# A change to a kernel

A Trainium2 kernel in Tile. Each change is traced through the code before it is run; then its result is given, and at the end why.

## The inputs

From the reference program:

~~~python
D_MODEL = 1024
BATCH = 1
SEQ = 512
DEPTH = 2
N_META = 16
CHUNK = 128
NORM_EPS = 1e-6
SSD_HEADS = 4
SSD_HEAD_DIM = 64
SSD_WIDTH = SSD_HEADS * SSD_HEAD_DIM
SSD_GROUPS = 2
SSD_STATE = 128
SSD_CONV = 4
SSD_CONV_CH = SSD_WIDTH + 2 * SSD_GROUPS * SSD_STATE
SSD_IN = SSD_WIDTH + SSD_CONV_CH + SSD_HEADS
RWKV_HEADS = 4
RWKV_HEAD_DIM = 64
RWKV_WIDTH = RWKV_HEADS * RWKV_HEAD_DIM
RWKV_DECAY_RANK = 64
RWKV_A_RANK = 64
RWKV_GATE_RANK = 128
RWKV_IN = 3 * RWKV_WIDTH + RWKV_DECAY_RANK + RWKV_A_RANK + RWKV_GATE_RANK
RWKV_GN_EPS = 64e-5
LRU_BLOCKS = 4
LRU_BLOCK_DIM = 64
LRU_WIDTH = LRU_BLOCKS * LRU_BLOCK_DIM
LRU_CONV = 4
LRU_C = 8.0
LRU_IN = 2 * LRU_WIDTH
RET_HEADS = 4
RET_QK_DIM = 32
RET_V_DIM = 64
RET_WIDTH = RET_HEADS * RET_V_DIM
RET_IN = 2 * RET_HEADS * RET_QK_DIM + 2 * RET_WIDTH
RET_GN_EPS = 1e-5
ROPE_BASE = 10000.0
MIX_IN = SSD_IN + RWKV_IN + LRU_IN + RET_IN
MIX_WIDTH = SSD_WIDTH + RWKV_WIDTH + LRU_WIDTH + RET_WIDTH
~~~

The reference program's inputs, by name, type and shape:

~~~text
x: float32 [1, 512, 1024]
meta_tokens: float32 [16, 1024]
pre_mix_norm: float32 [2, 1024]
post_mix_norm: float32 [2, 1024]
pre_ffn_norm: float32 [2, 1024]
post_ffn_norm: float32 [2, 1024]
w_in: float32 [2, 1024, 3332]
w_out: float32 [2, 1024, 1024]
ssd_conv_w: float32 [2, 4, 768]
ssd_conv_b: float32 [2, 768]
ssd_dt_bias: float32 [2, 4]
ssd_a_log: float32 [2, 4]
ssd_d: float32 [2, 4]
ssd_norm_w: float32 [2, 256]
rwkv_mu: float32 [2, 1024]
rwkv_w0: float32 [2, 256]
rwkv_w2: float32 [2, 64, 256]
rwkv_a0: float32 [2, 256]
rwkv_a2: float32 [2, 64, 256]
rwkv_g2: float32 [2, 128, 256]
rwkv_k_k: float32 [2, 256]
rwkv_k_a: float32 [2, 256]
rwkv_r_k: float32 [2, 4, 64]
rwkv_ln_w: float32 [2, 256]
rwkv_ln_b: float32 [2, 256]
lru_conv_w: float32 [2, 4, 256]
lru_conv_b: float32 [2, 256]
lru_wa: float32 [2, 4, 64, 64]
lru_ba: float32 [2, 256]
lru_wx: float32 [2, 4, 64, 64]
lru_bx: float32 [2, 256]
lru_lambda: float32 [2, 256]
ret_gn_w: float32 [2, 256]
ffn_w_gate: float32 [2, 1024, 2816]
ffn_w_up: float32 [2, 1024, 2816]
ffn_w_down: float32 [2, 2816, 1024]
~~~

## The kernel

This version passes the check below. Parts that the changes do not touch are left out, as marked.

~~~python
from collections import deque
from contextlib import ExitStack
import numpy as np
import concourse.bass as bass
import concourse.tile as tile
from concourse import mybir
from concourse._compat import with_exitstack
F32 = mybir.dt.float32
F32R = mybir.dt.float32r
I32 = mybir.dt.int32
AF = mybir.ActivationFunctionType
ALU = mybir.AluOpType
AX = mybir.AxisListType
PSUM = bass.MemoryType.PSUM
D = 1024
KD = 8
T = 528
NMETA = 16
DEPTH = 2
FT = 22
HALF = ((0, 264), (264, 264))
CHUNKS = ((0, 128), (128, 128), (256, 128), (384, 128), (512, 16))
NORM_EPS = 1e-6
RWKV_GN_EPS = 64e-5
RET_GN_EPS = 1e-5
UW = 540
_RW, _LR, _RE = 1028, 2052, 2564
IN_TILES = {
    "lat": _RW + 768, "k0": _RW + 256, "r0": _RW, "v0": _RW + 512,
    "k1": _RW + 384, "r1": _RW + 128, "v1": _RW + 640, "glat": _RW + 896,
    "rq": _RE, "rk": _RE + 128, "rv0": _RE + 256, "rv1": _RE + 384,
    "x0": 256, "x1": 384, "B0": 512, "B1": 640, "C0": 768, "C1": 896,
    "lx0": _LR, "lg0": _LR + 256, "lx1": _LR + 128, "lg1": _LR + 384,
    "rg0": _RE + 512, "rg1": _RE + 640, "z0": 0, "z1": 128,
}
IN_ORDER = list(IN_TILES)
NU_IN = len(IN_ORDER)
UNITS = NU_IN + 8 + 2 * FT + FT
Y_ORDER = ["rwkv0", "rwkv1", "lru0", "lru1", "ret0", "ret1", "ssd0", "ssd1"]
COLS = {}
NCOL = 0
for _n, _c in (
    ("pre_mix", 8), ("post_mix", 8), ("pre_ffn", 8), ("post_ffn", 8),
    ("sconv", 24), ("sconv_b", 6), ("s_d", 2), ("s_nw", 2),
    ("mu", 8), ("w0", 2), ("a0", 2), ("k_k", 2), ("k_a", 2), ("r_k", 2), ("ln_w", 2), ("ln_b", 2),
    ("lconv", 8), ("lconv_b", 2), ("ba", 2), ("bx", 2), ("lam", 2), ("gn_w", 2),
    ("dtb", 4), ("alog", 4),
):
    COLS[_n] = (NCOL, _c)
    NCOL += _c
def constants():
    p = np.arange(128)
    out = {}
    out["ident"] = np.eye(128)
    blk = (p[:, None] // 64 == p[None, :] // 64).astype(np.float64)
    out["blk64"] = blk
    out["cent"] = np.eye(128) - blk / 64
    s, t = p[:, None] % 64, p[None, :] % 64
    strict, incl = (s < t).astype(np.float64)[:, :64], (s <= t).astype(np.float64)[:, :64]
    out["gmask"] = np.concatenate([incl, strict, strict, incl], axis=1)
    c = np.arange(32)
    row = p % 64
    for b in (8, 16, 32):
        m = (row[:, None] // (2 * b) == c[None, :] // b) & (row[:, None] % (2 * b) >= b)
        out[f"lev{b}"] = m.astype(np.float64)
    out["bm8"] = (row[:, None] // 8 == np.arange(64)[None, :] // 8).astype(np.float64)
    out["id8"] = (row[:, None] % 8 == np.arange(8)[None, :]).astype(np.float64)
    out["tri"] = (p[:, None] <= p[None, :]).astype(np.float64)
    out["trirev"] = (p[:, None] > p[None, :]).astype(np.float64)
    out["negm"] = np.where(p[:, None] <= p[None, :], 0.0, -1e30)
    reset = np.ones((128, T))
    reset[:, ::64] = 0.0
    lg = np.log1p(-np.exp2(-5.0 - np.arange(4)))
    sc = 32.0 ** -0.5
    rel = p[None, :] - p[:, None]
    dec = np.where(rel[:, None, :] >= 0, np.exp(np.maximum(rel, 0)[:, None, :] * lg[None, :, None]), 0.0) * sc
    out["decT"] = dec.reshape(128, 512)
    hd = p // 32
    out["qdec"] = np.exp((p[None, :] + 1) * lg[hd][:, None])
    out["kdec"] = np.exp((127 - p)[:, None] * lg[hd][None, :]) * sc
    out["rblk"] = (hd[:, None] == (np.arange(256) // 64)[None, :]).astype(np.float64)
    out["hmask"] = (hd[:, None] == np.arange(4)[None, :]).astype(np.float64)
    out["gC"] = np.exp(128 * lg[hd])[:, None]
    half = 16
    freqs = (np.float32(10000.0) ** (-np.arange(half, dtype=np.float32) / np.float32(half))).astype(np.float32)
    ang = (np.arange(T, dtype=np.float32)[None, :] * freqs[p % 16][:, None]).astype(np.float32).astype(np.float64)
    rope = np.stack([np.cos(ang), np.sin(ang) * np.where(p % 32 < 16, -1.0, 1.0)[:, None], reset], axis=1)
    off, n = {}, 0
    for k, v in out.items():
        off[k] = (n, v.shape[1])
        n += v.shape[1]
    return np.concatenate([np.asarray(v, np.float32) for v in out.values()], axis=1), off, np.asarray(rope, np.float32)
CONST, COFF, ROPE = constants()
@with_exitstack
def trunk(ctx, tc, hT, wstream, wdt, cols, lora, lruw, const, rope, out, dbg=None):
    nc = tc.nc
    V, S, G, PE = nc.vector, nc.scalar, nc.gpsimd, nc.tensor
    dbg = dbg or {}
    cpool = ctx.enter_context(tc.tile_pool(name="cpool", bufs=1))
    wraw = ctx.enter_context(tc.tile_pool(name="wraw", bufs=3))
    whl = ctx.enter_context(tc.tile_pool(name="whl", bufs=3))
    ap = ctx.enter_context(tc.tile_pool(name="ap", bufs=16))
    up = ctx.enter_context(tc.tile_pool(name="up", bufs=NU_SLOTS))
    small = ctx.enter_context(tc.tile_pool(name="small", bufs=2))
    dram = ctx.enter_context(tc.tile_pool(name="dram", bufs=1, space=bass.MemoryType.DRAM))
    psb = ctx.enter_context(tc.tile_pool(name="psb", bufs=3, space=PSUM))
    psr = ctx.enter_context(tc.tile_pool(name="psr", bufs=3, space=PSUM))
    psm = ctx.enter_context(tc.tile_pool(name="psm", bufs=2, space=PSUM))
    ident = cpool.tile([128, 128], F32, name="ident")
    cst = cpool.tile([128, CONST.shape[1] - 128], F32, name="cst")
    def C(name, a=0, b=None):
        o, w = COFF[name]
        return cst[:, o - 128 + a : o - 128 + (w if b is None else b)]
    blk64 = C("blk64")
    id64 = cpool.tile([128, 64], F32, name="id64")
    ones = cpool.tile([128, 128], F32, name="ones")
    V.memset(ones, 1.0)
    eps_c = cpool.tile([128, 1], F32, name="eps_c")
    V.memset(eps_c, NORM_EPS)
    uid = [0]
    def nm(s):
        uid[0] += 1
        return f"{s}_{uid[0]}"
    def mx(shape=(128, 512)):
        return psm.tile(list(shape), F32, tag="mx", name=nm("mx"))
    def mxr(shape=(128, 512)):
        return psr.tile(list(shape), F32, tag="r", name=nm("mr"))
    def U(name, dt=F32, w=T):
        t = up.tile([128, UW], dt, tag="u", name=nm(name))
        return t[:, :w]
    def stt(eng, out, in0, scalar, in1, op0, op1):
        eng.scalar_tensor_tensor(out=out, in0=in0, scalar=scalar, in1=in1, op0=op0, op1=op1)
    def tt(eng, out, in0, in1, op):
        eng.tensor_tensor(out=out, in0=in0, in1=in1, op=op)
    def ts(eng, out, in0, s1, s2, op0, op1):
        eng.tensor_scalar(out=out, in0=in0, scalar1=s1, scalar2=s2, op0=op0, op1=op1)
    def mul(eng, out, a, b):
        tt(eng, out, a, b, ALU.mult)
    def add(eng, out, a, b):
        tt(eng, out, a, b, ALU.add)
    def sub(eng, out, a, b):
        tt(eng, out, a, b, ALU.subtract)
    def behind(after):
        stack = ExitStack()
        for a in after:
            stack.enter_context(tc.issue_after(a.ins))
        return stack
    last_hilo = []
    def hilo(hi, lo, src):
        last_hilo[:] = (S.copy(out=hi, in_=src), V.tensor_tensor(out=lo, in0=src, in1=hi.bitcast(F32), op=ALU.subtract))
    def rsqrt_small(v, n, m):
        r = small.tile([128, 32], F32, tag="rs_r", name=nm("rs_r"))[:n, :m]
        t = small.tile([128, 32], F32, tag="rs_t", name=nm("rs_t"))[:n, :m]
        hm = small.tile([128, 32], F32, tag="rs_h", name=nm("rs_h"))[:n, :m]
        ts(V, r.bitcast(I32), v.bitcast(I32), -0.5, float(0x5F3759DF), ALU.mult, ALU.add)
        V.tensor_scalar(out=hm, in0=v, scalar1=-0.5, scalar2=None, op0=ALU.mult)
        for _ in range(3):
            mul(V, t, r, r)
            mul(V, t, t, hm)
            stt(V, r, t, 1.5, r, ALU.add, ALU.mult)
        return r
    def softplus_small(x, n, m):
        tl = lambda s: small.tile([128, 32], F32, tag="sp_" + s, name=nm("sp"))[:n, :m]
        e, y, y2, p = tl("e"), tl("y"), tl("y2"), tl("p")
        S.activation(out=e, in_=x, func=AF.Abs)
        S.activation(out=e, in_=e, func=AF.Exp, scale=-1.0)
        V.tensor_scalar(out=y, in0=e, scalar1=2.0, scalar2=None, op0=ALU.add)
        V.reciprocal(out=y, in_=y)
        mul(V, y, y, e)
        mul(V, y2, y, y)
        V.tensor_scalar(out=p, in0=y2, scalar1=1.0 / 17, scalar2=None, op0=ALU.mult)
        for d in (15, 13, 11, 9, 7, 5, 3):
            stt(V, p, p, 1.0 / d, y2, ALU.add, ALU.mult)
        stt(V, p, p, 1.0, y, ALU.add, ALU.mult)
        V.tensor_scalar(out=y, in0=x, scalar1=0.0, scalar2=None, op0=ALU.max)
        o = small.tile([128, 32], F32, tag="sp_o", name=nm("sp_o"))[:n, :m]
        stt(V, o, p, 2.0, y, ALU.mult, ALU.add)
        return o
    class Stream:
        LA = 2
        def __init__(self):
            self.raw, self.q, self.extra = {}, deque(), {}
            self.nd = self.ns = self.ng = 0
        def dma(self):
            if self.nd < DEPTH * UNITS:
                r = wraw.tile([128, 1024], F32, tag="raw", name=nm("raw"))
                nc.sync.dma_start(out=r, in_=wstream[self.nd])
                self.raw[self.nd] = r
                self.nd += 1
        def split(self, after=()):
            with behind(after):
                self._split()
        def _split(self):
# ... lines 194 to 200 left out
            hi = pool.tile([128, 8, 128], F32R, tag="whi", name=nm("whi"), bufs=bufs)
            lo = pool.tile([128, 8, 128], F32R, tag="wlo", name=nm("wlo"), bufs=bufs)
# ... lines 203 to 206 left out
        def get(self):
            while self.ns <= self.ng + self.LA and self.ns < DEPTH * UNITS:
                self.split()
            self.ng += 1
            return self.q.popleft()
    W = Stream()
    def rstd_bc(accs, n, keep=None, prior=None):
        m = 88 if n % 88 == 0 else 128
        nch = n // m
        pc = mx()
        for c in range(nch):
            for i, acc in enumerate(accs):
                PE.matmul(pc[:m, c : c + 1], lhsT=acc[:, m * c : m * c + m], rhs=ones[:, 0:1], start=i == 0, stop=i == len(accs) - 1)
        if keep is None:
            rc = small.tile([128, 4], F32, tag="rc", name=nm("rc"))[:m, :nch]
        else:
            rc = keep[:m, 0, :nch]
        ms = pc[:m, :nch]
        if prior is not None:
            mul(V, rc, ms, prior[:m, 1, :nch])
            ms = rc
        S.activation(out=rc, in_=ms, func=AF.Sqrt, scale=1.0 / D, bias=eps_c[:m])
        V.reciprocal(out=rc, in_=rc)
        if prior is not None:
            mul(V, rc, rc, prior[:m, 0, :nch])
        if keep is not None:
            mul(V, keep[:m, 1, :nch], rc, rc)
        pr = mx()
        for c in range(nch):
            PE.matmul(pr[:, m * c : m * c + m], lhsT=rc[:, c : c + 1].to_broadcast([m, 128]), rhs=ident[:m, :m], start=True, stop=True)
        return pr[:, :n]
    class SumSq:
        def __init__(self, n):
            self.n, self.acc, self.cnt = n, None, 0
        def add(self, srcs):
            sq = pair_tile("sq", self.n)
            if isinstance(srcs, (list, tuple)):
                for a, src in enumerate(srcs):
                    S.activation(out=sq[:, a, :], in_=src, func=AF.Square)
            else:
                self.last = S.activation(out=sq, in_=srcs, func=AF.Square)
            self.merge(sq)
        def merge(self, sq):
            sq = sq.rearrange("p a b -> p (a b)")
            if self.cnt == 0:
                self.acc = sq
            else:
                add(V, self.acc, self.acc, sq)
            self.cnt += 1
        def rstd(self, **kw):
            w = self.acc.shape[1]
            return rstd_bc([self.acc[:, a : a + self.n] for a in range(0, w, self.n)], self.n, **kw)
    def pair(name, n, where=None):
        if where is up:
            t = up.tile([128, UW], F32R, tag="u", name=nm(name))
        else:
            t = (where or ap).tile([128, 528], F32R, tag="act", name=nm(name))
        t = t[:, 0 : 2 * n].rearrange("p (a b) -> p a b", a=2)
        return t[:, 0, :], t[:, 1, :]
    def split_half(name, src, n, pool=None):
        hi, lo = pair(name, n, pool)
        hilo(hi, lo, src)
        return hi, lo
    def norm_half(hs, n, wcol, ss, first=False):
        r = ss.rstd()
        res = []
        for k in range(KD):
            if k % 2 == 0:
                t = pair_tile("hnf", n)
            stt(V, t[:, k % 2, :], hs[k // 2][:, k % 2, :], wcol[:, k : k + 1], r, ALU.mult, ALU.mult)
            res.append(split_half("hn", t[:, k % 2, :], n))
            if first and k in (3, 7):
                W.split(tuple(last_hilo))
        return res
    def scaled_parts(t, n, wcol, k):
        hi, lo = pair("hn", n)
        S.activation(out=hi, in_=t, func=AF.Copy, scale=wcol[:, k : k + 1])
        stt(V, lo, t, wcol[:, k : k + 1], hi.bitcast(F32), ALU.mult, ALU.subtract)
        return hi, lo
    def pair_tile(name, n):
        return U(name, w=2 * n).rearrange("p (a b) -> p a b", a=2)
    def load_h(src, s, n, engines=(nc.sync,), tile=pair_tile):
        hs = [tile("h", n) for _ in range(KD // 2)]
        for k, t in enumerate(hs):
            engines[k % len(engines)].dma_start(out=t, in_=src[:, 2 * k : 2 * k + 2, s : s + n])
        return hs
    def big(ps, wt, acts, first, last):
        m = len(wt)
        for i, ((whi, wlo), (ahi, alo)) in enumerate(zip(wt, acts)):
            PE.matmul(ps, lhsT=whi, rhs=ahi, start=first and i == 0, stop=False)
            PE.matmul(ps, lhsT=whi, rhs=alo, start=False, stop=False)
            PE.matmul(ps, lhsT=wlo, rhs=ahi, start=False, stop=last and i == m - 1)
    def bank(n, i=0):
        return (psb.tile([128, 512], F32, tag="big", name=nm("pb")) if i == 0 else mxr())[:, :n]
    def product(w, acts, n, i=0):
        ps = bank(n, i)
        big(ps, [(w[0][:, k, :], w[1][:, k, :]) for k in range(KD)], acts, True, True)
        return ps
    colt = []
    def P(l, name, a=0, b=None):
        o, w = COLS[name]
        return colt[l][:, o + a : o + (w if b is None else b)]
    h_first = [load_h(hT, *HALF[0], engines=(nc.sync,))]
    for l in range(DEPTH):
        colt.append(cpool.tile([128, NCOL], F32, name=f"cols{l}"))
# ... lines 312 to 320 left out
    def first_norm(i):
        ss = SumSq(HALF[i][1])
        for t in h_first[i]:
            ss.add(t)
        if i == 0:
            W.split((ss.last,))
        hn[i] = norm_half(h_first[i], HALF[i][1], P(0, "pre_mix"), ss, i == 0)
    warm = cpool.tile([128, 1], F32, name="warm")
    S.activation(out=warm, in_=eps_c, func=AF.Sqrt)
# ... lines 330 to 333 left out
    with behind(first_hilo):
        lam_in = cpool.tile([128, 4], F32, name="lam_in")
        for l in range(DEPTH):
            V.tensor_scalar(out=lam_in[:, 2 * l : 2 * l + 2], in0=P(l, "lam"), scalar1=-1.0, scalar2=None, op0=ALU.mult)
        sp8 = cpool.tile([128, 4], F32, name="sp8")
        V.tensor_scalar(out=sp8, in0=softplus_small(lam_in, 128, 4), scalar1=8.0, scalar2=None, op0=ALU.mult)
        nsp8 = cpool.tile([128, 4], F32, name="nsp8")
        V.tensor_scalar(out=nsp8, in0=sp8, scalar1=-1.0, scalar2=None, op0=ALU.mult)
        der = []
        for l in range(DEPTH):
            d = {}
            def tl(name, w):
                return cpool.tile([128, w], F32, name=f"{name}{l}")
# ... lines 347 to 355 left out
    def tok_stats(y, n, var, c, tag):
        sq = small.tile([128, 256], F32, tag=tag, name=nm("gn_sq"), bufs=1)[:n]
        S.activation(out=sq, in_=y, func=AF.Square)
        V.tensor_reduce(out=var[:n, c, :], in_=sq.rearrange("p (h e) -> p h e", h=4), axis=AX.X, op=ALU.add)
    def gn_scale(var, eps):
        f = var.rearrange("p a b -> p (a b)")
        ts(V, f, f, 1.0 / 64, eps, ALU.mult, ALU.add)
        return rsqrt_small(f, 128, 20)
    def layer(l, halves, second, y_out):
        d = der[l]
        Pl = lambda name, a=0, b=None: P(l, name, a, b)
        lctx = ExitStack()
        cp = lctx.enter_context(tc.tile_pool(name=f"mix{l}", bufs=1))
        def finish(name, yf):
            k = Y_ORDER.index(name)
            for i, (s, n) in enumerate(halves):
                y_out[i][k] = split_half("y", yf[:, s : s + n], n)
        def proj_half(w, i, evac, b=0):
            s, n = HALF[i]
            evac(product(w, hn[i], n, b), s, n)
        def proj(evac):
            w = W.get()
            for i in range(2):
                proj_half(w, i, evac)
        def copy_to(dst, func=AF.Copy):
            return lambda ps, s, n: S.activation(out=dst[:, s : s + n], in_=ps, func=func)
        spilled, live = {}, {}
        def spill(name, func=AF.Copy):
            t = U("sp_" + name)
            proj(copy_to(t, func))
            dst = dram.tile([128, T], F32, name=nm("spill"))
            nc.sync.dma_start(out=dst, in_=t)
            spilled[name] = dst
        def keep(name, func=AF.Copy):
            live[name] = U(name)
            proj(copy_to(live[name], func))
        def fetch(name):
            if name in live:
                return live[name]
            t = U(name + "f")
            nc.sync.dma_start(out=t, in_=spilled[name])
            return t
        mu_idx = {"r0": 0, "r1": 1, "k0": 2, "k1": 3, "v0": 4, "v1": 5, "lat": 6, "glat": 7}
        rw = {}
        lora_t = cp.tile([128, 512], F32, tag="lora", name=nm("lora"))
        with behind(first_hilo):
            nc.scalar.dma_start(out=lora_t, in_=lora[l])
        edge = cp.tile([128, 8], F32, tag="edge", name=nm("edge"))
# ... lines 404 to 408 left out
            def f(ps, s, n):
                tmp = rw["tmp"]()[:, 0 : n + 1]
                S.activation(out=tmp[:, 1 : n + 1], in_=ps, func=AF.Copy, scale=mu)
                if s == 0:
                    V.memset(tmp[:, 0:1], 0.0)
                    S.copy(out=edge[:, i : i + 1], in_=tmp[:, n : n + 1])
                else:
                    S.copy(out=tmp[:, 0:1], in_=edge[:, i : i + 1])
                stt(V, dst[:, s : s + n], ps, omu, tmp[:, 0:n], ALU.mult, ALU.add)
            return f
        def rwkv_lat():
            S.activation(out=rw["lat"][0:64], in_=rw["lat"][0:64], func=AF.Tanh)
        def rwkv_reset(pp):
            rw["reset"] = pp.tile([128, T], F32, tag="reset", name=nm("reset"), bufs=1)
            nc.scalar.dma_start(out=rw["reset"], in_=rope[:, 2])
        def slots(t, j, i0, i1):
            for c, i in ((0, i0), (1, i1)):
                yield (t[:, j, 0:4, c, i, :],
                       lambda x, c=c: x[:, 0:512].rearrange("p (a b c) -> p a b c", a=4, b=2)[:, :, c, :],
                       lambda x, o, c=c: x[:, 0:520].rearrange("p (a b c) -> p a b c", a=4, b=2)[:, :, c, o : o + 64])
            yield t[:, j, 4, 0, i0, 0:16], lambda x: x[:, 512:528], lambda x, o: x[:, 520 + o : 536 + o]
        def rwkv_decays(pp, js):
            lat = rw["lat"]
            for j in js:
                rw[f"ld{j}"], rw[f"a{j}"] = (pp.tile([128, UW], F32, tag="pre", name=nm(x))[:, :T] for x in ("ld", "a"))
                for s, n in HALF:
                    for rows, dst, b in ((slice(0, 64), rw[f"ld{j}"], "w0"), (slice(64, 128), rw[f"a{j}"], "a0")):
                        ps = mxr()[:, :n]
                        PE.matmul(ps, lhsT=lora_t[rows, 128 * j : 128 * j + 128], rhs=lat[rows, s : s + n], start=True, stop=True)
                        S.activation(out=dst[:, s : s + n], in_=ps, func=AF.Sigmoid, bias=Pl(b, j, j + 1))
        def rwkv_pre(j, pp):
            Up = lambda name, w=T: pp.tile([128, UW], F32, tag="pre", name=nm(name))[:, :w]
# ... lines 441 to 450 left out
            nr = small.tile([128, 12], F32, tag="kk_n", name=nm("kk_n"))[:88]
# ... lines 452 to 484 left out
        def rwkv_bonus(j):
            r, k, v = rw[f"r{j}"], rw[f"k{j}"], rw[f"v{j}"]
            stt(V, r, r, Pl("r_k", j, j + 1), k, ALU.mult, ALU.mult)
            bv_t[j] = cp.tile([128, T], F32, tag="bv", name=nm("bv"), bufs=2)
            for s, n in HALF:
                ps = mxr()[:, :n]
                PE.matmul(ps, lhsT=blk64, rhs=r[:, s : s + n], start=True, stop=True)
                mul(V, bv_t[j][:, s : s + n], ps, v[:, s : s + n])
            S.activation(out=bv_t[j], in_=bv_t[j], func=AF.Identity, bias=Pl("ln_b", j, j + 1))
        def token_major(cp, tag, n=5):
            t = cp.tile([128, n, 256], F32, tag=tag, name=nm("yc"))
            return [t[:, c, :] for c in range(n)]
        def rwkv_core(rp):
            core = lambda name, shape, bufs=1: rp.tile(shape, F32, tag="rc_" + name, name=nm(name), bufs=bufs)
            AR, BK, PC = rw["AR"], rw["BK"], rw["PC"]
# ... lines 500 to 502 left out
            var = cp.tile([128, 5, 4], F32, tag="rc_var", name=nm("var"))
# ... lines 504 to 511 left out
            for p in range(5):
# ... lines 513 to 526 left out
                RZ = core("RZ", [128, 2, 4, 128])
                BT = core("BT", [128, 2, 4, 64])
# ... lines 529 to 531 left out
                GM = []
# ... lines 533 to 613 left out
                QT = core("QT", [128, 2, 2, 64])
                GT = core("GT", [128, 2, 2, 64])
# ... lines 616 to 666 left out
                m = small.tile([128, 4], F32, tag="gn_m", name=nm("gn_m"))[:nt]
# ... lines 668 to 693 left out
        def conv(name, wname, bname, i):
            xp = U(name + "p", w=T + 3)
            V.memset(xp[:, 0:3], 0.0)
            proj(lambda ps, s, n: S.copy(out=xp[:, 3 + s : 3 + s + n], in_=ps))
            t = U(name + "c")
            w = Pl(wname, 4 * i, 4 * i + 4)
            S.activation(out=t, in_=xp[:, 0:T], func=AF.Identity, scale=w[:, 0:1], bias=Pl(bname, i, i + 1))
            for q in range(1, 4):
                stt(V, t, xp[:, q : q + T], w[:, q : q + 1], t, ALU.mult, ALU.add)
            return t
        def ssd_conv(name, i):
            t = conv(name, "sconv", "sconv_b", i)
            S.activation(out=t, in_=t, func=AF.Silu)
            sd[name] = t
        def ssd_dt(cp):
            w4 = cp.tile([128, KD, 4], F32, tag="wdt", name=nm("wdt"))
            w8 = cp.tile([128, KD, 8], F32R, tag="wdt8", name=nm("wdt8"))
# ... lines 711 to 713 left out
            raw = U("dtraw")[0:8]
            for i, (s, n) in enumerate(HALF):
                ps = mx()[0:8, :n]
                for k in range(KD):
                    for q in range(2):
                        PE.matmul(ps, lhsT=w8[:, k, :], rhs=hn[i][k][q], start=k == 0 and q == 0, stop=k == KD - 1 and q == 1)
                V.tensor_copy(raw[:, s : s + n], ps)
            pt = mx()
            for c, (t0, n) in enumerate(CHUNKS):
                PE.transpose(pt[:n, 8 * c : 8 * c + 8], raw[:, t0 : t0 + n], ident[0:8, 0:8])
            tl = lambda name, k=5: cp.tile([128, k, 4], F32, tag=name, name=nm(name))
            dt, lo = tl("dt"), tl("dtlo")
            V.memset(dt[:, 4, :], 0.0)
            V.memset(lo[:, 4, :], 0.0)
            for t, o in ((dt, 0), (lo, 4)):
                V.tensor_copy(t[:, 0:4, :], pt[:, 0:32].rearrange("p (a b) -> p a b", b=8)[:, :, o : o + 4])
                V.tensor_copy(t[0:16, 4, :], pt[0:16, 32 + o : 36 + o])
            add(V, dt, dt, lo)
            add(V, dt, dt, Pl("dtb").unsqueeze(1).to_broadcast([128, 5, 4]))
            f = lambda x: x.rearrange("p a b -> p (a b)")
            V.tensor_copy(f(dt), softplus_small(f(dt), 128, 20))
            dta = tl("dta")
            mul(V, dta, dt, d["A"].unsqueeze(1).to_broadcast([128, 5, 4]))
            pa = mx()
            PE.matmul(pa[:, 0:16], lhsT=C("tri"), rhs=f(dta)[:, 0:16], start=True, stop=True)
            PE.matmul(pa[0:16, 16:20], lhsT=C("tri")[0:16, 0:16], rhs=f(dta)[0:16, 16:20], start=True, stop=True)
# ... lines 740 to 749 left out
        def ssd_core(cp):
            core = lambda name, shape, bufs=1: cp.tile(shape, F32, tag="sc_" + name, name=nm(name), bufs=bufs)
            h4 = lambda x: x.rearrange("p (h e) -> p h e", h=4)
            St = None
            yf = [cp.tile([128, T], F32, tag="syf", name=nm("syf"), bufs=2) for _ in range(2)]
            for c, (t0, n) in enumerate(CHUNKS):
                tk = slice(t0, t0 + n)
                tail = c == 4
                pt = mx()
                for i, name in enumerate(("x0", "x1") if tail else ("x0", "x1", "B0", "B1")):
                    PE.transpose(pt[:n, 128 * i : 128 * i + 128], sd[name][:, tk], ident)
                xdt = core("xdt", [128, 4, 64])
                tt(V, xdt[:n], h4(pt[:n, 0:256]), sd["dt"][:n, c, :].unsqueeze(2).to_broadcast([n, 4, 64]), ALU.mult)
                if not tail:
                    Bt = core("Bt", [128, 256])
                    S.copy(out=Bt, in_=pt[:, 256:512])
                    xdd = core("xdd", [128, 4, 64])
                    tt(G, xdd, xdt, sd["dec"][:, c, :].unsqueeze(2).to_broadcast([128, 4, 64]), ALU.mult)
                pb = mx()
                for h in range(4):
                    PE.matmul(pb[:, 128 * h : 128 * h + n], lhsT=sd["dta"][:n, c, h : h + 1].to_broadcast([n, 128]),
                              rhs=C("tri")[:n, :n], start=True, stop=True)
                pc = mx()
                for g in range(2):
                    PE.matmul(pc[:n, 128 * g : 128 * g + n], lhsT=sd[f"B{g}"][:, tk], rhs=sd[f"C{g}"][:, tk], start=True, stop=True)
                L = core("L", [128, 4, 128])
                for h in range(4):
                    stt(V, L[:n, h, :n], pb[:n, 128 * h : 128 * h + n], sd["acs"][:n, c, h : h + 1], C("negm")[:n, :n],
                        ALU.subtract, ALU.min)
                S.activation(out=L[:n, :, :n], in_=L[:n, :, :n], func=AF.Exp)
                for g in range(2):
                    tt(V, L[:n, 2 * g : 2 * g + 2, :n], L[:n, 2 * g : 2 * g + 2, :n],
                       pc[:n, 128 * g : 128 * g + n].unsqueeze(1).to_broadcast([n, 2, n]), ALU.mult)
                py = mx()
                for h in range(4):
                    PE.matmul(py[:n, 64 * h : 64 * h + 64], lhsT=L[:n, h, :n], rhs=xdt[:n, h, :], start=True, stop=True)
                ysb = core("ysb", [128, 256])
                if St is None:
                    S.copy(out=ysb[:n], in_=py[:n, 0:256])
                else:
                    for g in range(2):
                        PE.matmul(py[:n, 256 + 128 * g : 384 + 128 * g], lhsT=sd[f"C{g}"][:, tk], rhs=St[:, 2 * g : 2 * g + 2, :],
                                  start=True, stop=True)
                    tt(V, h4(ysb[:n]), h4(py[:n, 256:512]), sd["ea"][:n, c, :].unsqueeze(2).to_broadcast([n, 4, 64]), ALU.mult)
                    add(V, ysb[:n], ysb[:n], py[:n, 0:256])
                if not tail:
                    pS = mx()
                    for g in range(2):
                        PE.matmul(pS[:, 128 * g : 128 * g + 128], lhsT=Bt[:, 128 * g : 128 * g + 128],
                                  rhs=xdd[:, 2 * g : 2 * g + 2, :], start=True, stop=True)
                    Sn = core("S", [128, 4, 64], 2)
                    if St is None:
                        S.copy(out=Sn, in_=h4(pS[:, 0:256]))
                    else:
                        for h in range(4):
                            stt(V, Sn[:, h, :], St[:, h, :], sd["tot"][:, c, h : h + 1], pS[:, 64 * h : 64 * h + 64], ALU.mult, ALU.add)
                    St = Sn
                pt2 = mx()
                for j in range(2):
                    PE.transpose(pt2[:, 128 * j : 128 * j + n], ysb[:n, 128 * j : 128 * j + 128], ident[:n, :n])
                    stt(V, yf[j][:, tk], sd[f"x{j}"][:, tk], Pl("s_d", j, j + 1), pt2[:, 128 * j : 128 * j + n], ALU.mult, ALU.add)
            sd["yf"] = yf
        def ssd_final():
            yf = sd["yf"]
            for j in range(2):
                z = fetch(f"z{j}")
                mul(V, yf[j], yf[j], z)
                sq = UL("ssq")
                S.activation(out=sq, in_=yf[j], func=AF.Square)
                pc = mx()
                for q in range(6):
                    PE.matmul(pc[:88, q : q + 1], lhsT=sq[:, 88 * q : 88 * q + 88], rhs=ones[:, 0:1], start=True, stop=True)
                v = small.tile([128, 8], F32, tag="ss_v", name=nm("ss_v"))[:88, 0:6]
                ts(V, v, pc[:88, 0:6], 1.0 / 128, NORM_EPS, ALU.mult, ALU.add)
                r = rsqrt_small(v, 88, 6)
                for i, (s, n) in enumerate(HALF):
                    ps = mx()[:, :n]
                    for q in range(3):
                        e = 3 * i + q
                        PE.matmul(ps[:, 88 * q : 88 * q + 88], lhsT=r[:, e : e + 1].to_broadcast([88, 128]), rhs=ident[:88, :88],
                                  start=True, stop=True)
                    stt(V, yf[j][:, s : s + n], yf[j][:, s : s + n], Pl("s_nw", j, j + 1), ps, ALU.mult, ALU.mult)
                finish(f"ssd{j}", yf[j])
        lr = {}
        def lru_w(cp):
            lr["w"] = cp.tile([128, 4, 128], F32, tag="lruw", name=nm("lruw"))
            with behind(first_hilo):
                nc.scalar.dma_start(out=lr["w"], in_=lruw[l])
        def lru_x(j):
            lr[j] = conv(f"lx{j}", "lconv", "lconv_b", j)
        def lru_core(j):
            xc = lr[j]
            tr, ti = UL("ltr"), UL("lti")
            for s, n in HALF:
                for i, (dst, b) in enumerate(((tr, "ba"), (ti, "bx"))):
                    ps = mxr()[:, :n]
                    PE.matmul(ps, lhsT=lr["w"][:, 2 * i + j, :], rhs=xc[:, s : s + n], start=True, stop=True)
                    S.activation(out=dst[:, s : s + n], in_=ps, func=AF.Sigmoid, bias=Pl(b, j, j + 1))
            th, a2 = UL("lth"), UL("la2")
            S.activation(out=th, in_=tr, func=AF.Tanh, scale=d["sp8"][:, j : j + 1])
            S.activation(out=tr, in_=tr, func=AF.Exp, scale=d["nsp8"][:, j : j + 1])
            S.activation(out=a2, in_=tr, func=AF.Square)
            stt(V, a2, a2, 1.0, th, ALU.add, ALU.mult)
            S.activation(out=a2, in_=a2, func=AF.Sqrt)
            mul(V, ti, ti, xc)
            mul(V, ti, ti, a2)
            V.tensor_tensor_scan(out=xc, data0=tr, data1=ti, initial=0.0, op0=ALU.mult, op1=ALU.add)
        def lru_y(j):
            gb = fetch(f"lg{j}")
            mul(V, lr[j], lr[j], gb)
        re = {}
        def ret_tables():
            re["cos"], re["sin"] = U("cos"), U("sin")
            nc.scalar.dma_start(out=re["cos"], in_=rope[:, 0])
            nc.scalar.dma_start(out=re["sin"], in_=rope[:, 1])
        def ret_rope(name):
            sw = fetch(name)
            t, o = U(name + "c"), U(name)
            mul(V, t, sw, re["cos"])
            V.stream_shuffle(out=o, in_=sw, mask=[(i + 16) % 32 for i in range(32)])
            mul(V, o, o, re["sin"])
            add(V, o, o, t)
            re[name] = o
            return t
        def ret_q():
            qd = ret_rope("rq")
            mul(V, qd[:, 0:512].rearrange("p (a b) -> p a b", a=4), re["rq"][:, 0:512].rearrange("p (a b) -> p a b", a=4),
                C("qdec").unsqueeze(1).to_broadcast([128, 4, 128]))
            mul(V, qd[:, 512:528], re["rq"][:, 512:528], C("qdec", 0, 16))
            re["qd"] = qd
        def ret_core(cp):
            core = lambda name, shape, bufs=1: cp.tile(shape, F32, tag="re_" + name, name=nm(name), bufs=bufs)
            h4 = lambda x: x.rearrange("p (h e) -> p h e", h=4)
            var = core("var", [128, 5, 4], 1)
            V.memset(var, 1.0)
            yc = token_major(cp, "re_yc")
            v = [fetch("rv0"), fetch("rv1")]
            R = None
            for c, (t0, n) in enumerate(CHUNKS):
                tk = slice(t0, t0 + n)
                tail = c == 4
                pt = mx()
                for j in range(2):
                    PE.matmul(pt[:n, 128 * j : 128 * j + 128], lhsT=v[j][:, tk], rhs=C("cent"), start=True, stop=True)
                if not tail:
                    PE.transpose(pt[:n, 256:384], re["rk"][:, tk], ident)
                vt = core("vt", [128, 256])
                S.copy(out=vt[:n], in_=pt[:n, 0:256])
                qx = core("qx", [128, 4, 128])
                tt(V, qx[:, :, :n], re["rq"][:, tk].unsqueeze(1).to_broadcast([128, 4, n]),
                   C("hmask").unsqueeze(2).to_broadcast([128, 4, n]), ALU.mult)
                psc = mx().rearrange("p (h t) -> p h t", h=4)
                PE.matmul(psc[:n, :, :n], lhsT=re["rk"][:, tk], rhs=qx[:, :, :n], start=True, stop=True)
                sc = core("sc", [128, 4, 128])
                mul(V, sc[:n, :, :n], psc[:n, :, :n], C("decT").rearrange("p (h t) -> p h t", h=4)[:n, :, :n])
                py = mx()
                if R is not None:
                    PE.matmul(py[:n, 0:256], lhsT=re["qd"][:, tk], rhs=R, start=True, stop=False)
                for h in range(4):
                    PE.matmul(py[:n, 64 * h : 64 * h + 64], lhsT=sc[:n, h, :n], rhs=vt[:n, 64 * h : 64 * h + 64],
                              start=R is None, stop=R is None or h == 3)
                if not tail:
                    kd = core("kd", [128, 128])
                    mul(V, kd, pt[:, 256:384], C("kdec"))
                    pk = mx()
                    PE.matmul(pk[:, 0:256], lhsT=kd, rhs=vt, start=True, stop=True)
                    Rn = core("R", [128, 256], 2)
                    mul(V, Rn, pk[:, 0:256], C("rblk"))
                    if R is not None:
                        stt(V, Rn, R, C("gC"), Rn, ALU.mult, ALU.add)
                    R = Rn
                S.copy(out=yc[c][:n], in_=py[:n, 0:256])
                tok_stats(py[:n, 0:256], n, var, c, "re_sq")
            re["var"], re["yc"] = var, yc
        def ret_final():
            h4 = lambda x: x.rearrange("p (h e) -> p h e", h=4)
            yc = re["yc"]
            rs = gn_scale(re["var"], RET_GN_EPS)
            g = [fetch("rg0"), fetch("rg1")]
            for c, (t0, n) in enumerate(CHUNKS):
                mul(V, h4(yc[c][:n]), h4(yc[c][:n]), rs[:n, 4 * c : 4 * c + 4].unsqueeze(2).to_broadcast([n, 4, 64]))
                pt = mxr()
                for j in range(2):
                    PE.transpose(pt[:, 128 * j : 128 * j + n], yc[c][:n, 128 * j : 128 * j + 128], ident[:n, :n])
                    stt(V, g[j][:, t0 : t0 + n], pt[:, 128 * j : 128 * j + n], Pl("gn_w", j, j + 1),
                        g[j][:, t0 : t0 + n], ALU.mult, ALU.mult)
        names = IN_ORDER[:7]
        with tc.tile_pool(name=f"wxi{l}", bufs=4) as wx:
            for q in range(3, 7):
                W.extra[l * UNITS + q] = wx, 4
            ws = [W.get() for _ in names[:3]]
            evac = [rwkv_mix(n) for n in names]
            rw["tmp"] = lambda: wx.tile([128, HALF[0][1] + 1], F32, tag="mixed", name=nm("mixed"), bufs=2)
            for n in names:
                V.memset(rw[n][:, 0:1], 0.0)
            for q in range(2):
                proj_half(ws[q], 0, evac[q], q % 2)
            second()
            ws += [W.get() for _ in names[3:]]
            for q in range(2, 7):
                proj_half(ws[q], 0, evac[q], q % 2)
            for q, (w, f) in enumerate(zip(ws, evac)):
                proj_half(w, 1, f, q % 2)
                if q == 0:
                    rwkv_lat()
        with tc.tile_pool(name=f"rw{l}", bufs=1) as rp:
            rw["AR"] = rp.tile([128, 2, 5, 2, 3, 64], F32, tag="AR", name=nm("AR"))
            rw["BK"] = rp.tile([128, 2, 5, 2, 2, 64], F32, tag="BK", name=nm("BK"))
            rw["PC"] = rp.tile([128, 2, 8], F32, tag="PC", name=nm("PC"))
            with tc.tile_pool(name=f"pre{l}", bufs=10) as pp:
                rw["tmp"] = lambda: U("mixed")
                rwkv_reset(pp)
                rwkv_decays(pp, (0,))
                proj(rwkv_mix("glat"))
                S.activation(out=rw["glat"], in_=rw["glat"], func=AF.Sigmoid)
                rwkv_decays(pp, (1,))
                rwkv_pre(0, pp)
                rwkv_pre(1, pp)
                keep("rq")
                keep("rk")
            with tc.tile_pool(name=f"core{l}", bufs=1) as rc:
                rwkv_core(rc)
        late = lctx.enter_context(tc.tile_pool(name=f"late{l}", bufs=20))
        UL = lambda name: late.tile([128, T], F32, tag="late", name=nm(name))
# ... lines 974 to 977 left out
        ret_q()
        ret_rope("rk")
        ret_core(cp)
        for i, name in enumerate(("x0", "x1", "B0", "B1", "C0", "C1")):
            ssd_conv(name, i)
        ssd_dt(cp)
        ssd_core(cp)
        lru_w(cp)
        for j in range(2):
            lru_x(j)
# ... lines 988 to 1000 left out
    rb = [cpool.tile([128, HALF[0][1]], F32, name=f"rb{i}") for i in range(2)]
    rc2 = [cpool.tile([128, 2, 4], F32, name=f"rc{i}") for i in range(2)]
    def post_half(srcs, r, n, store, hs, wcol=None, sq=True):
        parts = []
        for q in range(KD // 2):
            mul(V, srcs[q], srcs[q], r.unsqueeze(1).to_broadcast([128, 2, n]))
            add(V, hs[q], hs[q], srcs[q])
            if wcol is not None:
                for a in range(2):
                    parts.append(scaled_parts(hs[q][:, a, :], n, wcol, 2 * q + a))
        ss = SumSq(n) if sq else None
        for q in range(KD // 2):
            store(q, hs[q])
            if sq:
                ss.add(hs[q])
        return ss, parts
    def run_layer(l, second, h_in):
        last = l == DEPTH - 1
        halves = ((16, 256), (272, 256)) if last else HALF
        base = l * UNITS
        y = [[None] * KD, [None] * KD]
        layer(l, halves, second, y)
        if "y" in dbg and l == dbg.get("layer", 0):
            for k in range(KD):
                for i, (s, n) in enumerate(halves):
                    nc.sync.dma_start(out=dbg["y"][:, k, s : s + n], in_=y[i][k][0].bitcast(F32))
        if dbg.get("stop"):
            return None, None
        h_new = dram.tile([128, KD, T], F32, name=nm("hdram"))
        hn2, ss2 = [None, None], [None, None]
        g = [[None, None] for _ in range(FT)]
        def gate_up(f, i, wg, wu, pool=up):
            n = halves[i][1]
            pg, pu = product(wg, hn2[i], n), product(wu, hn2[i], n, 1)
            if f == 0:
                S.copy(out=rb[i][:, :n], in_=ss2[i].rstd(keep=rc2[i]))
            gf = U("gf", w=n)
            mul(V, gf, pg, rb[i][:, :n])
            S.activation(out=gf, in_=gf, func=AF.Silu)
            mul(V, gf, gf, pu)
            g[f][i] = split_half("g", gf, n, pool)
        sqs = [None, None]
        def evac(ps, dst, m, i, wname, sums):
            if m % 2 == 0:
                sqs[i] = pair_tile("sq", halves[i][1])
            S.activation(out=sqs[i][:, m % 2, :], in_=ps, func=AF.Square)
            S.activation(out=dst[m // 2][:, m % 2, :], in_=ps, func=AF.Copy, scale=P(l, wname, m, m + 1))
            if m % 2:
                sums[i].merge(sqs[i])
        with ExitStack() as octx:
            wx = octx.enter_context(tc.tile_pool(name=f"wxo{l}", bufs=6))
# ... lines 1052 to 1055 left out
            with tc.tile_pool(name=f"op{l}", bufs=16) as op:
                op_pair = lambda name, n: op.tile([128, 528], F32, tag="o", name=nm(name))[:, : 2 * n].rearrange("p (a b) -> p a b", a=2)
                o = [[op_pair("o", n) for _ in range(KD // 2)] for s, n in halves]
                hs = [load_h(h_in, s, n, tile=op_pair) for s, n in halves]
                sums = [SumSq(n) for s, n in halves]
                def out_half(m, i, w):
                    n = halves[i][1]
                    ps = product(w, y[i], n, i)
                    evac(ps, o[i], m, i, "post_mix", sums)
                def chain(i):
                    s, n = halves[i]
                    store = lambda q, t: nc.sync.dma_start(out=h_new[:, 2 * q : 2 * q + 2, s : s + n], in_=t)
                    ss2[i], hn2[i] = post_half(o[i], sums[i].rstd(), n, store, hs[i], P(l, "pre_ffn"))
                w0 = W.get()
                out_half(0, 0, w0)
# ... lines 1071 to 1085 left out
        with tc.tile_pool(name=f"ff{l}", bufs=NU2_SLOTS) as ff:
# ... lines 1087 to 1094 left out
            h_out = None if last else dram.tile([128, KD, T], F32, name=nm("hdram"))
            pss = {}
            def down(u, w, i):
                n = halves[i][1]
                q = 8 * u
                while q < 8 * u + 8:
                    m, k = divmod(q, FT)
                    cnt = min(8 * u + 8 - q, FT - k)
                    if k == 0:
# ... lines 1104 to 1107 left out
                    if k + cnt == FT:
                        if m % 2 == 0:
                            od[i].append(ap.tile([128, 528], F32, tag="act", name=nm("od"))[:, : 2 * n].rearrange("p (a b) -> p a b", a=2))
                        evac(pss[m, i], od[i], m, i, "post_ffn", sums)
                    q += cnt
            def end(i):
                s, n = halves[i]
                hs = load_h(h_mid, s, n)
                if last:
                    store = lambda q, t: (nc.sync, nc.scalar)[q % 2].dma_start(out=out[:, 2 * q : 2 * q + 2, s - NMETA : s - NMETA + n], in_=t)
                else:
                    store = lambda q, t: nc.sync.dma_start(out=h_out[:, 2 * q : 2 * q + 2, s : s + n], in_=t)
                ss, _ = post_half(od[i], sums[i].rstd(prior=rc2[i]), n, store, hs, sq=not last)
                if not last:
                    hn[i] = norm_half(hs, n, P(l + 1, "pre_mix"), ss)
# ... lines 1123 to 1140 left out
NU_SLOTS = 16
NU2_SLOTS = 32
def layout(inp):
    f = {k: np.asarray(v) for k, v in inp.items()}
    L = DEPTH
    h = np.concatenate([f["meta_tokens"], f["x"][0]], axis=0)
    hT = np.ascontiguousarray(h.T.reshape(KD, 128, T).transpose(1, 0, 2))
    def tiles(w):
        K, M = w.shape
        return w.reshape(K // 128, 128, M // 128, 128).transpose(2, 1, 0, 3)
# ... lines 1151 to 1161 left out
        streams.append(np.concatenate([win, wo, gu, wd], axis=0))
# ... lines 1163 to 1165 left out
    def col(v):
        return v.reshape(-1, 128).T
# ... lines 1168 to 1183 left out
        cl.append(np.concatenate([part[n] for n in COLS], axis=1))
# ... lines 1185 to 1194 left out
_NAMES = ["hT", "wstream", "wdt", "cols", "lora", "lruw", "const", "rope"]
def kernel(**inputs):
# ... lines 1197 to 1200 left out
    for name, a in zip(_NAMES, layout(inputs)):
        a = np.ascontiguousarray(a)
        arrays[f"in_{name}_dram"] = a
        args.append(nc.dram_tensor(f"in_{name}_dram", a.shape, mybir.dt.from_np(a.dtype), kind="ExternalInput").ap())
    o = nc.dram_tensor("out_0_dram", (128, KD, T - NMETA), F32, kind="ExternalOutput").ap()
# ... lines 1206 to 1211 left out
~~~

## The check

Each version is built for the chip and then run in the instruction-level simulator with its race detector on. The run must end, and the outputs must be finite and agree with the reference within bounds. A version can fail by a data race, a semaphore race, a deadlock, NaN or inf, wrong values, a read of memory that it has not written, or a refusal by the build. The simulator fills memory that was never written with NaN and refuses most reads of bytes that still belong to an earlier tile. Tile gives a tile its slot at its first write; tiles of one tag take their slots in the order in which the code first writes them, while other ready work may be reordered; a deadlock over slots is found when the kernel is built. The race detector takes semaphore waits and drains, with what follows from them, as order. Queue order serves between TensorE's matmuls and transposes, except in the row-tile case below; on another engine it does not order a compute instruction's write after an earlier compute instruction's read, whatever the distance. It also counts as data races, when nothing orders them, two engines on one PSUM bank and 32-partition quadrant, reads included; two matmuls from different row tiles of one tiling mode into one bank and quadrant; and two Pool instructions in which different Q7 cores both read or both write the same 16 partitions, the cores being counted from each operand's start partition. A wait on an engine's compute instruction covers its earlier compute instructions. Most reads of SBUF or PSUM bytes last written under another tensor's name are refused, padding included.

## Change 1, to the kernel above

~~~diff
--- before.py
+++ after.py
@@ -117,6 +117,8 @@
     V.memset(ones, 1.0)
     eps_c = cpool.tile([128, 1], F32, name="eps_c")
     V.memset(eps_c, NORM_EPS)
+    eps_r = cpool.tile([128, 1], F32, name="eps_r")
+    V.memset(eps_r, RET_GN_EPS)
     uid = [0]
     def nm(s):
         uid[0] += 1
@@ -880,9 +882,7 @@
         def ret_core(cp):
             core = lambda name, shape, bufs=1: cp.tile(shape, F32, tag="re_" + name, name=nm(name), bufs=bufs)
             h4 = lambda x: x.rearrange("p (h e) -> p h e", h=4)
-            var = core("var", [128, 5, 4], 1)
-            V.memset(var, 1.0)
-            yc = token_major(cp, "re_yc")
+            yr = core("yr", [128, 2, T])
             v = [fetch("rv0"), fetch("rv1")]
             R = None
             for c, (t0, n) in enumerate(CHUNKS):
@@ -895,19 +895,22 @@
                     PE.transpose(pt[:n, 256:384], re["rk"][:, tk], ident)
                 vt = core("vt", [128, 256])
                 S.copy(out=vt[:n], in_=pt[:n, 0:256])
-                qx = core("qx", [128, 4, 128])
-                tt(V, qx[:, :, :n], re["rq"][:, tk].unsqueeze(1).to_broadcast([128, 4, n]),
-                   C("hmask").unsqueeze(2).to_broadcast([128, 4, n]), ALU.mult)
-                psc = mx().rearrange("p (h t) -> p h t", h=4)
-                PE.matmul(psc[:n, :, :n], lhsT=re["rk"][:, tk], rhs=qx[:, :, :n], start=True, stop=True)
+                psc = [mx().rearrange("p (h t) -> p h t", h=4) for _ in range(2)]
+                for h in range(4):
+                    rows = slice(32 * h, 32 * h + 32)
+                    PE.matmul(psc[h % 2][:n, h // 2, :n], lhsT=re["rk"][rows, tk], rhs=re["rq"][rows, tk], start=True, stop=True)
                 sc = core("sc", [128, 4, 128])
-                mul(V, sc[:n, :, :n], psc[:n, :, :n], C("decT").rearrange("p (h t) -> p h t", h=4)[:n, :, :n])
+                for i in range(2):
+                    mul(V, sc[:n, i::2, :n], psc[i][:n, 0:2, :n], C("decT").rearrange("p (h t) -> p h t", h=4)[:n, i::2, :n])
                 py = mx()
                 if R is not None:
-                    PE.matmul(py[:n, 0:256], lhsT=re["qd"][:, tk], rhs=R, start=True, stop=False)
+                    for j in range(2):
+                        PE.matmul(py[:, 128 * j : 128 * j + n], lhsT=R[:, 128 * j : 128 * j + 128], rhs=re["qd"][:, tk],
+                                  start=j == 0, stop=False, skip_group_check=True)
                 for h in range(4):
-                    PE.matmul(py[:n, 64 * h : 64 * h + 64], lhsT=sc[:n, h, :n], rhs=vt[:n, 64 * h : 64 * h + 64],
-                              start=R is None, stop=R is None or h == 3)
+                    j, hh = divmod(h, 2)
+                    PE.matmul(py[64 * hh : 64 * hh + 64, 128 * j : 128 * j + n], lhsT=vt[:n, 64 * h : 64 * h + 64], rhs=sc[:n, h, :n],
+                              start=R is None and j == 0, stop=True, skip_group_check=True)
                 if not tail:
                     kd = core("kd", [128, 128])
                     mul(V, kd, pt[:, 256:384], C("kdec"))
@@ -918,21 +921,21 @@
                     if R is not None:
                         stt(V, Rn, R, C("gC"), Rn, ALU.mult, ALU.add)
                     R = Rn
-                S.copy(out=yc[c][:n], in_=py[:n, 0:256])
-                tok_stats(py[:n, 0:256], n, var, c, "re_sq")
-            re["var"], re["yc"] = var, yc
+                S.copy(out=yr[:, :, tk], in_=py[:, 0:256].rearrange("p (j t) -> p j t", j=2)[:, :, :n])
+            re["yr"] = yr
         def ret_final():
-            h4 = lambda x: x.rearrange("p (h e) -> p h e", h=4)
-            yc = re["yc"]
-            rs = gn_scale(re["var"], RET_GN_EPS)
+            yr = re["yr"]
             g = [fetch("rg0"), fetch("rg1")]
-            for c, (t0, n) in enumerate(CHUNKS):
-                mul(V, h4(yc[c][:n]), h4(yc[c][:n]), rs[:n, 4 * c : 4 * c + 4].unsqueeze(2).to_broadcast([n, 4, 64]))
-                pt = mxr()
-                for j in range(2):
-                    PE.transpose(pt[:, 128 * j : 128 * j + n], yc[c][:n, 128 * j : 128 * j + 128], ident[:n, :n])
-                    stt(V, g[j][:, t0 : t0 + n], pt[:, 128 * j : 128 * j + n], Pl("gn_w", j, j + 1),
-                        g[j][:, t0 : t0 + n], ALU.mult, ALU.mult)
+            for j in range(2):
+                sq = UL("rsq")
+                S.activation(out=sq, in_=yr[:, j, :], func=AF.Square)
+                for s, n in HALF:
+                    ps = mxr()[:, :n]
+                    PE.matmul(ps, lhsT=blk64, rhs=sq[:, s : s + n], start=True, stop=True)
+                    S.activation(out=sq[:, s : s + n], in_=ps, func=AF.Sqrt, scale=1.0 / 64, bias=eps_r)
+                V.reciprocal(out=sq, in_=sq)
+                stt(V, g[j], yr[:, j, :], Pl("gn_w", j, j + 1), g[j], ALU.mult, ALU.mult)
+                mul(V, g[j], g[j], sq)
         names = IN_ORDER[:7]
         with tc.tile_pool(name=f"wxi{l}", bufs=4) as wx:
             for q in range(3, 7):
~~~

### Trace

1. The diff, hunk by hunk.
- Hunk 1 adds `eps_r`, [128,1] fp32 in `cpool`, set by `V.memset` to 1e-5.
- Hunk 2 drops `var` and `yc` and adds `yr`, [128,2,528] fp32, tag `re_yr`, one slot.
- Hunk 3 drops `qx`. It adds two `psc` tiles of tag `mx` (pool `psm`, `bufs=2`), four matmuls on 32-row slices of `rk` and `rq`, and two strided multiplies into `sc`. It also rewrites the `py` matmuls feature-major with new start flags.
- Hunk 4 copies `py` into `yr`, drops `tok_stats`, and rewrites `ret_final` with `UL("rsq")`, `mxr()` banks, `blk64`, Sqrt and `V.reciprocal`.

2. `eps_r`. It is written at the top and read only as `bias=eps_r` in `ret_final`, an SBUF pointer operand over 128 partitions, matching `ps`. The memset covers every byte read.

3. `yr`. It takes 2·528·4 = 4224 bytes per partition. Removed are `re_yc` (5120), `qx` (2048), `var` (80) and `re_sq` (1024), so SBUF use falls. The chunks write columns 0–128 up to 512–528 for both j, which is all 528 columns before `ret_final` reads them.

4. Slots of tag `mx`, chunk c=0. `psm` has two slots, and a tile holds its slot from first write until all its accessors finish. The tiles in order of first write:
- `pt`, written by the `cent` matmuls and `PE.transpose(pt[:n, 256:384], ...)`, takes slot 1.
- `psc[0]`, first written at h=0, takes slot 2.
- `psc[1]`, first written at h=1, needs a third slot.
- `py` follows, then `pk`.

5. When is `pt` released? Its readers are `S.copy(out=vt[:n], in_=pt[:n, 0:256])` and `mul(V, kd, pt[:, 256:384], C("kdec"))`. The second is written after the `py` matmuls, but does not depend on them: it depends on `pt` and the `vt` copy that reads the same bank before it, on `cst` and on the single `re_kd` slot, free at c=0. Ready work may be reordered, so it can run early. The passing code confirms this is needed: there `pt` and `psc` hold both slots, `py` takes the slot of `psc` after the `sc` multiply, and `pk` takes that of `pt` after `kd`. That order needed no hoisting. Correction: the passing code does not confirm it, and the claim rests only on the reordering rule.

6. Can `psc[1]` get a slot without any hoisting? `psc[0]` is released after its writers h=0 and h=2 and its reader, the i=0 multiply. The h=2 matmul is not a first write, and its inputs `rk`, `rq` and the slot of `psc[0]` are ready, so it can pass the blocked h=1 matmul. Two exits exist:
- `kd` and the `vt` copy finish, `pt` frees, and `psc[1]` takes slot 1.
- h=2 and the i=0 multiply finish, `psc[0]` frees slot 2.

Then `py` takes one freed slot and `pk` the other, after the i=1 multiply. `py` is released by the `yr` copy. For c=1 to 3, `kd` needs the earlier `kd` released by the earlier `pk` matmul, which came before this `pt` in tag order. At c=4 `pt` frees after the `vt` copy alone. No cycle forms.

7. Row tiles in `psc`. The slices are `rows` = 0–32, 32–64, 64–96 and 96–128. The Trainium skill, "TensorE: Matmul & The Clock Gate", states that the tile's row position follows the start partition of the operands, at 0/32/64/96. That makes four distinct row tiles of one mode (K=32, M=n). Destinations:
- h=0: row tile 0, `psc[0][:n, 0, :n]`, columns 0–128.
- h=1: row tile 32, `psc[1]`, columns 0–128.
- h=2: row tile 64, `psc[0][:n, 1, :n]`, columns 128–256.
- h=3: row tile 96, `psc[1]`, columns 128–256.

Each `psc` tile is 512 fp32, one bank. At c=0, n=128, so h=0 and h=2 both write quadrants 0–3 of the same bank. The same holds for h=1 and h=3.

8. Does anything order h=0 and h=2? They have the same inputs, and neither reads what the other writes. Both sit on TensorE, where two instructions get queue order only. The check accepts queue order on TensorE except across row tiles, and names this pair as a data race. The Trainium skill, "PSUM — Partial Sum Buffer", warns that different row tiles may not access one bank at once, and that disjoint columns in a bank and quadrant still collide.

Could a slot wait supply order? If the order is h0, h1, h2, then h1 waits for the release of `pt`. That release waits on the `vt` copy and `kd`, which wait on the `pt` matmuls, issued before h=0. It says nothing of h=0 completing. If h=2 is hoisted directly behind h=0, no wait lies between them at all. For h=1 and h=3, both follow the same slot wait with nothing after it. The pair is unordered on each of these schedules, first at layer 0, chunk 0.

9. Start flags within `psc`. h=2's `start=True` clears the bits of the bank, not h=0's data, and nothing accumulates afterwards. The multiply pairs `sc[:, i::2]` (heads i, i+2) with `psc[i][:, 0:2]` and `decT[:, i::2]`, which matches `h % 2`, `h // 2`. It has one PSUM input, and the two multiplies fill all four heads.

10. `py` flags.
- c=0: h=0 (partitions 0–64) and h=1 (64–128) have j=0 and start, clearing quadrants 0–1 and 2–3. h=2 and h=3 write columns 128–256 with clear bits and overwrite.
- c≥1: the j=0 `R` matmul starts over all four quadrants, j=1 overwrites columns 128 to 128+n, and the four head matmuls add onto set bits.

All start at partition row 0, so they share a row position and differ only in columns. The values are yᵀ: `vt`ᵀ·`sc` plus `R`ᵀ·`qd`. At c=4 the copy reads `[:, :, :16]`, exactly what was written. What `skip_group_check` accepts is something the Trainium skill does not say.

11. `ret_final`. `blk64` sums squares over each 64-feature head, and `v` is already centred by `cent`, so sqrt(sum/64 + 1e-5) equals the old scale's denominator. `sq` is overwritten per half after the matmul reads it, a cross-engine dependency that Tile tracks. The argument is at least 1e-5, so the reciprocal is finite. `UL` is defined before `ret_core(cp)` runs; the call site of `ret_final` is left out.

12. Weighing. The slot pressure of steps 4–6 resolves by reordering, so a build-time deadlock is possible but unlikely. A refusal over the partition-96 operand or the start flags is not shown by any printed line. The collision of step 8 needs no particular timing: two row tiles write one bank and quadrant with only queue order between them. The version should build and then fail with a data race on `psc` in the first retention chunk.

Verdict before the run: it fails with a data race (chance of passing: 5 in 100).

### Result

The version failed with a data race.

~~~text
PsumBankConflict: PSUM bank conflict (core 0): PE WRITE(mx_372_2312) and the earlier PE WRITE(mx_372_2312) both use PSUM bank 7, partitions 0-31, and nothing orders them: the earlier instruction is PE instruction #721 and engine PE is only synchronized with PE instructions through #704. PSUM collision: two Tensor Engine matmuls from different row tiles (stationary operands at SBUF partitions 0 and 64, tiling mode 32x128) write the same PSUM bank quadrant (partitions 0-127 and 0-127) without ordering. The PE array runs different row tiles of one tiling mode concurrently; on trn2 this is NRT error 1004 (PSUM_COLLISION) at 4 or more fp32 columns per matmul and silently wrong sums at 1-2 columns.
Prior Instruction I-2314 :  PE Matmult out=[dt.float32@mx_372_2312_set:[[512, 128], [1, 128]]] in=[dt.float32@rq_366_2292_set:[[540, 32], [1, 128]], dt.float32@rk_368_2300_set:[[540, 32], [1, 128]]] start_tensor_calc=True stop_tensor_calc=True tile_size=(32, 128) tile_position=(0, 0) 
Current Instruction I-2316 :  PE Matmult out=[dt.float32@mx_372_2312_set+128:[[512, 128], [1, 128]]] in=[dt.float32@rq_366_2292_set+34560:[[540, 32], [1, 128]], dt.float32@rk_368_2300_set+34560:[[540, 32], [1, 128]]] start_tensor_calc=True stop_tensor_calc=True tile_size=(32, 128) tile_position=(64, 0)  update:S[PE_49]+=2
~~~

## Trying a fix

Step 8 found this: `mx_372` is `psc[0]`, I-2314 is h=0 at tile position (0, 0), and I-2316 is h=2 at (64, 0), offset 128. The pair h=1, h=3 in `psc[1]` has the same slip. Each of four row tiles needs its own bank.

~~~diff
--- before.py
+++ after.py
@@ -896,11 +896,11 @@
                 vt = core("vt", [128, 256])
                 S.copy(out=vt[:n], in_=pt[:n, 0:256])
-                psc = [mx().rearrange("p (h t) -> p h t", h=4) for _ in range(2)]
+                psc = [mx(), mxr(), mxr(), mxr()]
                 for h in range(4):
                     rows = slice(32 * h, 32 * h + 32)
-                    PE.matmul(psc[h % 2][:n, h // 2, :n], lhsT=re["rk"][rows, tk], rhs=re["rq"][rows, tk], start=True, stop=True)
+                    PE.matmul(psc[h][:n, :n], lhsT=re["rk"][rows, tk], rhs=re["rq"][rows, tk], start=True, stop=True)
                 sc = core("sc", [128, 4, 128])
-                for i in range(2):
-                    mul(V, sc[:n, i::2, :n], psc[i][:n, 0:2, :n], C("decT").rearrange("p (h t) -> p h t", h=4)[:n, i::2, :n])
+                for h in range(4):
+                    mul(V, sc[:n, h, :n], psc[h][:n, :n], C("decT", 128 * h, 128 * h + n)[:n])
                 py = mx()
                 if R is not None:
~~~

Each head's scores now get a bank of their own: one `mx` slot and the three slots of `psr`. A bank is reused only after its reader's multiply, so no two row tiles meet unordered. PSUM stays at 3+3+2 banks. `pt` and `psc[0]` hold both `mx` slots and `py` follows, as in the passing code. The remaining risk lies in what the race hid: the `py` start flags and the new `ret_final`, both of which trace as right. Chance of passing: 86 in 100.

The patched version passed the check.

The run confirms the repair in the simulator; the patched version was not run on a chip. The patch cures the fault, needs no wait among a chunk's four score matmuls, and gives up the paired multiplies for four, with all three `psr` slots in use. The cause's "Each of four row tiles needs its own bank" is too strict: a wait between two row tiles would order them in one bank too. No other printed place shows the slip.

## Why change 1 failed

The deciding rule is the one that step 8 cites: different row tiles of one tiling mode may not write one bank and quadrant unordered, and queue order does not serve there. The original kernel was safe because one matmul over all 128 partitions wrote `psc`.

A chip would meet this fault: the message reports error 1004 at 4 or more fp32 columns per matmul, and these write 128.

The trace in hindsight. Steps 7 and 8 decided it, with chunk 0 confirmed by the offsets; layer 0 is likely.

Step 5's "The passing code confirms this is needed" is false and was withdrawn in place: the original order `pt`, `psc`, `py`, `pk` needs no early `kd`.

The failing version built, which settles the slot deadlock of steps 4–6 and a refusal by the build over the partition-96 operand or `skip_group_check`. The patched version keeps the `py` flags and `ret_final`, so what steps 10 and 11 expect of their values holds in the simulator. It has one `psc` tile beside `pt` in tag `mx`, so it does not test the two of step 4. Step 10's "differ only in columns" is not exact at c=4: there the head matmuls read 16 rows and the `R` matmuls 128, though all start at row 0. Step 11 rested on the left-out call of `ret_final`.

To carry over. When a matmul is split into slices whose operands start at different partitions, list each slice's row tile and destination PSUM tile. Two row tiles of one mode writing one bank and quadrant collide even at disjoint columns, unless a wait or an explicit drain orders them.
